# Two-layer trunk with feed-forward, recurrent, retention and attention mixing

A Trainium2 kernel in Tile, and a series of changes to it. Each change is traced through the code, then its result is given.

Each layer runs a feed-forward block, a mixer block and a second feed-forward block over 640 tokens, with the residual kept in the eight `x` tiles. The mixer consists of generators (`branch`, `lru`, `dproj`, `dvalues`, `retention`, `qkv`, `qktr`, attention and `down`), and the letters of `ORDER` advance one generator by one step each. Most weights arrive by DMA, are split into high and low halves in "wide" tiles, and are handed out by `take()` in the order that `plan` derives from the same `ORDER`; `mm3` multiplies the halves in three products. Activations live in `NSLOT` "w" slots, weights and softmax rows in `NWIDE` wide slots, and matmul results in PSUM tags S and M, whose counts `banks` sets. The framework derives every wait from the accesses to each tile, and a slot is taken at a tile's first write and freed after its last reader.

## The inputs

The reference program's inputs, by name, type and shape:

~~~text
x_prompt: float32 [1, 128, 1024]
x_sample: float32 [1, 512, 1024]
cache_a_k: float32 [1, 2, 256, 2, 64]
cache_a_v: float32 [1, 2, 256, 2, 64]
cache_b_k: float32 [1, 2, 256, 2, 64]
cache_b_v: float32 [1, 2, 256, 2, 64]
state_c: float32 [1, 2, 2, 256]
state_d: float32 [1, 2, 2, 4, 64, 64]
c: float32 [1, 1024]
c_ctx: float32 [1024]
norm1_g: float32 [2, 1024]
norm2_g: float32 [2, 1024]
norm3_g: float32 [2, 1024]
w_mod: float32 [2, 1024, 9216]
b_mod: float32 [2, 9216]
ffn1_wg: float32 [2, 1024, 2816]
ffn1_wu: float32 [2, 1024, 2816]
ffn1_wd: float32 [2, 2816, 1024]
ffn2_wg: float32 [2, 1024, 2816]
ffn2_wu: float32 [2, 1024, 2816]
ffn2_wd: float32 [2, 2816, 1024]
w_in: float32 [2, 1024, 2560]
w_out: float32 [2, 1024, 1024]
a_qn: float32 [2, 64]
a_kn: float32 [2, 64]
a_sink: float32 [2, 4]
b_qn: float32 [2, 64]
b_kn: float32 [2, 64]
c_conv_w: float32 [2, 4, 256]
c_conv_b: float32 [2, 256]
c_wa: float32 [2, 2, 4, 64, 64]
c_ba: float32 [2, 2, 256]
c_wx: float32 [2, 2, 4, 64, 64]
c_bx: float32 [2, 2, 256]
c_lambda: float32 [2, 2, 256]
d_theta: float32 [2, 2, 4]
d_norm_g: float32 [2, 256]
~~~

## The kernel

This version passes the check below. Parts that the changes do not touch are left out, as marked.

~~~python
import concourse.bass as bass
import concourse.tile as tile
from concourse import mybir
F32 = mybir.dt.float32
F32R = mybir.dt.float32r
BF = mybir.dt.bfloat16
AF = mybir.ActivationFunctionType
OP = mybir.AluOpType
AX = mybir.AxisListType.X
L = 2
T = 640
CTX = 128
KC = 8
FF = 22
PARTS = ((0, 4), (4, 8), (8, 12), (12, 16), (16, 19), (19, 22))
PLAIN = ((5, 4), (4, 3))
ONPOOL = (1, 1)
SUMS = (2, 1)
CONSTS = 4
NMOD = ((48, 40), (40, 0))
AHEAD = 2
DEEP = 7
TICKS = (3.0, 0.3, 0.8, 1.0)
HALF = ((320, 640), (0, 320))
ROWS = (slice(0, 64), slice(64, 128))
EPS = 1e-6
SLOT = 648
NSLOT = 41
NTHIN = 14
NALT = 5
NWIDE = 15
NLAST = (6, 3)
LEAD = 1
APART = (0, 6, 7)
SUM_AT = 50
BC_AT = 80
SUM1 = 1
BC1 = 4
ORDER = (
    "CaCCCCvLvrLarvvvLLLbsLvpLrprbrssrqsrsrLsptrsLpppqLp|spqtpqLsptqpqpqtq!mqmqmqMmqMmuMmcMmMmuMmMmcMmuMm"
    "cMmMmuMmMmcMmMmcMmMmcMnMncMMnNncNnNncNnNncNnNncNnNncNnNncNnNncNnNncNnNncNNNN",) * L
def segs(a, b):
    out = []
    if a < CTX:
        out.append((a, min(b, CTX), 1))
    if b > CTX:
        out.append((max(a, CTX), b, 0))
    return out
def trunk(tc, A, O):
    nc = tc.nc
    V, S, G, PE, D = nc.vector, nc.scalar, nc.gpsimd, nc.tensor, nc.sync
    from contextlib import ExitStack, nullcontext
    with ExitStack() as es:
        cp = es.enter_context(tc.tile_pool(name="const", bufs=1))
        lp = es.enter_context(tc.tile_pool(name="layer", bufs=1))
        wp = es.enter_context(tc.tile_pool(name="work", bufs=NSLOT))
        pp = es.enter_context(tc.tile_pool(name="wide", bufs=NWIDE))
        sm = es.enter_context(tc.tile_pool(name="small", bufs=4))
        psum = {}
        def banks(two, one):
            if psum:
                psum["cm"].__exit__(None, None, None)
            psum["cm"] = tc.tile_pool(name="psum", bufs=1, space=bass.MemoryType.PSUM, reuse_waits="tile")
# ... lines 64 to 66 left out
        def other():
            if alt:
                alt["cm"].__exit__(None, None, None)
            alt["cm"] = tc.tile_pool(name="alt", bufs=1, reuse_waits="tile")
            alt.update(pool=alt["cm"].__enter__(), n=0)
        def slot(name, dt=F32, w=SLOT):
            return wp.tile([128, w], dt, tag="w", name=name)
        def thin(name, w):
            return alt["pool"].tile([128, w], F32, tag="t", name=name, bufs=NTHIN)
        def tslot(name):
# ... lines 77 to 79 left out
            return alt["pool"].tile([128, T], F32R, tag="T", name=name, bufs=NALT)
        def wide(name, w=1024, dt=F32):
            return pp.tile([128, w], dt, tag="wide", name=name)
        def small(name, w, p=128):
            return sm.tile([p, w], F32, tag=name, name=name)
        def psS(name):
            return psum["pool"].tile([128, 1024], F32, tag="S", name=name, bufs=psum["two"])
        def psM(name):
            return psum["pool"].tile([128, 512], F32, tag="M", name=name, bufs=psum["one"])
        def load(name, w, src=None, dt=F32, pool=None, p=128):
            t = (pool or cp).tile([p, w], dt, name=name, tag=name)
            D.dma_start(out=t, in_=A[name] if src is None else src)
            return t
        def bcast(name, w, off=0, pool=None, tag=None):
            t = (pool or cp).tile([128, w], F32, name=tag or name, tag=tag or name)
# ... lines 95 to 101 left out
        x = [cp.tile([128, T], F32, name=f"x{d}") for d in range(KC)]
# ... lines 103 to 108 left out
        ng32 = cp.tile([128, L * 24], F32, name="ng32")
        nb1 = cp.tile([128, KC], F32, name="nb1")
        ones = cp.tile([128, 1], F32, name="ones")
        V.memset(ones, 1.0)
        neghalf = cp.tile([128, 16], F32, name="neghalf")
# ... lines 114 to 120 left out
        def fetch(upto):
            while state["raw"] <= min(upto, len(raws) - 1):
# ... lines 123 to 132 left out
                state["raw"] += 1
        def parts(src, n):
            if n <= 512:
                t = wide("wp", dt=F32R)
                hi, lo = t[:, :n], t[:, 512:512 + n]
            else:
                hi, lo = wide("whi", dt=F32R)[:, :n], wide("wlo", dt=F32R)[:, :n]
            def go():
                S.activation(hi, src, AF.Copy)
                V.tensor_sub(lo, src, hi.bitcast(F32))
            if state["hold"] is None:
                go()
            else:
                state["hold"].append(go)
            return hi, lo
        def take(ahead=2, deep=0):
            i = state["taken"]
            state["taken"] += 1
            while state["ready"] <= min(i + ahead, len(items) - 1):
                r, make = items[state["ready"]]
                fetch(r)
                fetched[state["ready"]] = make()
                state["ready"] += 1
            fetch(items[min(i + ahead + deep, len(items) - 1)][0])
            return fetched.pop(i)
# ... lines 158 to 166 left out
        def seven(gate, up):
# ... lines 168 to 171 left out
            def a11():
                st["g"] = tiles.pop(r - 1)
                return parts(st["g"][:, :512], 512)
# ... lines 175 to 179 left out
            def s2():
                V.tensor_sub(st["s"][:, 512:], st["s"][:, :512], st["g"][:, :512])
                return parts(st["s"][:, 512:], 512)
            def s4():
                st["s4"] = wide("ws")
                V.tensor_sub(st["s4"][:, :512], st["g"][:, 512:], st["s"][:, 512:])
                return parts(st["s4"][:, :512], 512)
            def s3():
                V.tensor_sub(st["s4"][:, 512:], st["g"][:, :512], st["u"][:, :512])
                return parts(st["s4"][:, 512:], 512)
            items.append((r - 1, a11))
            for make in (s1, s2, s4, s3, lambda: parts(st["g"][:, 512:], 512), lambda: parts(st["u"][:, 512:], 512)):
                items.append((r, make))
        def plan():
            for l in range(L):
                ffn_units(l, 0)
                own = {"C": {0: 3, 1: 4, 3: 5}, "a": {0: 6, 1: 7}, "b": {0: 8, 1: 9}}
                own = {t: {i: [(A["wint"][l, c], 1024)] for i, c in v.items()} for t, v in own.items()}
                own["v"] = {0: [(A["wdv"][l, h], 1024) for h in range(2)]}
                for t, m in (("p", 0), ("q", 1)):
                    own[t] = {6 * i: [(A["wqkv"][l, m, 2 * i + h], 1024) for h in range(2)] for i in range(2)}
                own["c"] = {4 * h: [(A["wocd"][l, h], 1024)] for h in range(4)}
                for c in range(3):
                    plain(A["wint"][l, c], 1024)
                done = {}
                for t in ORDER[l]:
                    i = done.get(t, 0)
                    done[t] = i + 1
                    for u in own.get(t, {}).get(i, ()):
                        plain(*u)
                for h in range(4):
                    plain(A["woab"][l, h], 1024)
                ffn_units(l, 1)
        def ffn_units(l, w):
            for k0, k1 in PARTS:
                for f in range(k0, k1):
                    gu = [A["wgu"][l, w, f, i] for i in range(2)]
                    if f < PLAIN[l][w]:
                        for ap in gu:
                            plain(ap, 1024)
                    else:
                        seven(*gu)
                n = (k1 - k0) * 128
                for d in range(0, KC, 2):
                    halved(A["wd"][l, w, d:d + 2, :, k0 * 128:k1 * 128].rearrange("d p n -> p d n"), n)
        plan()
        def mm3(out, wh, wl, xh, xl, first, last, more=False):
            PE.matmul(out, wh, xh, start=first, stop=False, skip_group_check=more)
            PE.matmul(out, wh, xl, start=False, stop=False, skip_group_check=more)
            mark["pe"] = PE.matmul(out, wl, xh, start=False, stop=last, skip_group_check=more)
        def split(src, name, w=T):
            h = slot(name + "h", F32R, w)
            l = slot(name + "l", F32R, w)
            S.activation(h, src, AF.Copy)
            V.tensor_sub(l, src, h.bitcast(F32))
            return h, l
# ... lines 236 to 243 left out
        def mod_until(key):
            while key not in modt:
                mod_step()
# ... lines 247 to 254 left out
        def mod_row(l, g, k, c):
            if (l, g) not in modraw:
                modraw[(l, g)] = sm.tile([128, 2, KC], F32, tag="modraw", name="modraw", bufs=3)
# ... lines 258 to 298 left out
        def mod_post(l, g, k0, k1, raw=None):
            if k0 == 0:
                modfin[(l, g)] = cp.tile([128, 2, KC], F32, name=f"mod{g}", tag=f"mod{g}", bufs=1)
# ... lines 302 to 359 left out
        def norm_t(half, k, sc, t=None):
# ... lines 361 to 366 left out
            return t
        def norm_h(half, k, h, t, sh, keep=False):
            a, b = HALF[half]
            if k not in h:
# ... lines 371 to 403 left out
        def quarters(h, q):
# ... lines 405 to 410 left out
            return {"11": [cut(h[j], one) for j in range(4)], "21": [cut(h[j + 4], one) for j in range(4)],
                    "22": [cut(h[j + 4], two) for j in range(4)], "t1": [cut(q["t12"][j], one) for j in range(4)],
                    "t2": [cut(q["t12"][j], two) for j in range(4)], "t4": [cut(h[j], two) for j in range(4)],
                    "t3": [cut(q["t3"][j // 2], (one, two)[j % 2]) for j in range(4)]}
        def gemm(out, unit, xs, a, b, off=0, nk=KC, ks=None, base=0):
            wh, wl = unit
            for k in range(nk) if ks is None else ks:
                w0 = off + k * 128
                xh, xl = xs[k]
                mm3(out[:, a - base:b - base], wh[:, w0:w0 + 128], wl[:, w0:w0 + 128], xh[:, a:b], xl[:, a:b], k == 0, k == nk - 1)
        def first(l, n):
            h = {}
            hf = {}
# ... lines 424 to 481 left out
        def ffn(l, w, nxt, nmod):
# ... lines 483 to 500 left out
            def strassen(q):
                X = psS("x")[:, :320]
                Y = psM("y")[:, :320]
                Z = psM("z")[:, :320]
# ... lines 505 to 534 left out
            for pi, (k0, k1) in enumerate(PARTS):
# ... lines 536 to 577 left out
                for _ in down(KC, 1, k1 - k0, hid, range(k0, k1), gate, end and nxt, n=NLAST[0]):
                    if not end:
                        tick(2)
        def down(nd, per, nk, xs, ks, gate, final=False, halves=False, n=0):
            def evac(d, pv, a, b, base=0):
                for s0, s1, c in segs(a, b):
                    V.scalar_tensor_tensor(x[d][:, s0:s1], pv[:, s0 - base:s1 - base], gate[:, c, d:d + 1], x[d][:, s0:s1],
                                           OP.mult, OP.add)
                if final:
                    sumsq(d, a, b, APART)
            last = nd - n if final else nd
            xl = [xs[k] for k in ks]
            for d in range(last):
                if d % per == 0:
                    u = take() if per > 1 else take(AHEAD, DEEP)
                off = (d % per) * nk * 128
                if halves:
                    if psum["two"] == 3:
                        pt = psS("dn")[:, 192:832]
                    for a, b in HALF:
                        pv, base = (pt, 0) if psum["two"] == 3 else (psM("dn"), a)
                        gemm(pv, u, xl, a, b, off=off, nk=nk, base=base)
                        evac(d, pv, a, b, base)
                        yield
                    continue
                pv = psS("dn")[:, 192:832]
                for a, b in HALF:
                    gemm(pv, u, xl, a, b, off=off, nk=nk)
                evac(d, pv, 0, T)
                yield
            if final:
                us = []
                for d in range(last, nd):
                    if d % per == 0 or per == 1:
                        u = take(1)
                    us.append(u)
                at = 0
                for half, (a, b) in enumerate(HALF):
                    for i in range(n):
                        pv = psS("dn")[:, :320]
                        for k in range(nk):
                            gemm(pv, us[i], xl, a, b, off=((last + i) % per) * nk * 128, nk=nk, ks=(k,), base=a)
                            if half == 1:
                                at += 1
                                if at == SUM_AT * n * nk // 100:
                                    norm_sum(0)
                                if at == BC_AT * n * nk // 100:
                                    norm_bcast(0)
                        evac(last + i, pv, a, b, a)
                yield
        C = {}
        def mixer_consts():
            rcos = load("rcos", 256)
            rsin = load("rsin", 256)
            masks = load("masks", 256, dt=BF)
            idb = cp.tile([128, 128], BF, name="idb")
            V.tensor_copy(idb, idn)
            blk2 = load("blk2", 2)
            ccol = load("ccol", L * 40)
            scol = load("scol", 2)
            sink = bcast("sink", L * 4)
            negsink = cp.tile([128, L * 4], F32, name="negsink")
            V.tensor_scalar(negsink, sink, -1.0, None, OP.mult)
            stc = cp.tile([128, L, 2, 2], F32, name="stc")
            temps = wide("temps")
            used = [0]
            def tiny(name, w):
                if name in ("lru_n", "lru_p", "lg", "nlg", "kdec", "dgain8"):
                    return cp.tile([128, w], F32, name=name)
                used[0] += w
                return temps[:, used[0] - w:used[0]]
            def atanh2(z, w, nm):
                z2 = tiny(nm + "z2", w)
                V.tensor_mul(z2, z, z)
                r = tiny(nm + "r", w)
                V.memset(r, 2.0 / 17.0)
                for k in range(7, -1, -1):
                    V.tensor_mul(r, r, z2)
                    V.tensor_scalar(r, r, 2.0 / (2 * k + 1), None, OP.add)
                V.tensor_mul(r, r, z)
                return r
            yield
            ebase = tiny("ebase", 24)
            V.memset(ebase, 2.718281828459045)
            lam = ccol[:, 28 * L:32 * L]
# ... lines 663 to 704 left out
            V.tensor_mul(lg_s, lg_s, lg_m)
            V.tensor_scalar(lg_m, lg_m, -1.0, 1.0, OP.mult, OP.add)
            V.tensor_mul(lg_l, lg_l, lg_m)
            lg = tiny("lg", wl_)
            V.tensor_sub(lg, lg_l, lg_s)
            nlg = tiny("nlg", wl_)
            V.tensor_scalar(nlg, lg, -1.0, None, OP.mult)
            yield
            kd_x = tiny("kd_x", 8 * L)
            for l in range(L):
                V.tensor_scalar(kd_x[:, 8 * l:8 * l + 4], lg[:, 12 * l:12 * l + 4], scol[:, 1:2], None, OP.mult)
                V.tensor_scalar(kd_x[:, 8 * l + 4:8 * l + 8], lg[:, 12 * l + 4:12 * l + 8], scol[:, 0:1], None, OP.mult)
            kdec = tiny("kdec", 8 * L)
            G.tensor_tensor(kdec, ebase[:, :8 * L], kd_x, op=OP.pow)
            dgain = ccol[:, 38 * L:40 * L]
            dgain8 = tiny("dgain8", 2 * L)
            V.tensor_scalar(dgain8, dgain, 8.0, None, OP.mult)
            C.update(rcos=rcos, rsin=rsin, masks=masks, idb=idb, blk2=blk2, ccol=ccol, sink=sink, negsink=negsink, stc=stc, lru_n=lru_n, lru_p=lru_p, lg=lg, nlg=nlg, kdec=kdec, dgain8=dgain8)
        def mixers(l):
            rcos, rsin, masks, idb, blk2, ccol, sink, negsink, stc, lru_n, lru_p, lg, nlg, kdec, dgain8 = [C[n] for n in "rcos rsin masks idb blk2 ccol sink negsink stc lru_n lru_p lg nlg kdec dgain8".split()]
            cc = ccol
            CW = lambda j, c: cc[:, l * 10 + c * 5 + j:l * 10 + c * 5 + j + 1]
            o1 = 10 * L
            BA = lambda d, c: cc[:, o1 + l * 4 + d * 2 + c:o1 + l * 4 + d * 2 + c + 1]
            o2 = 14 * L
            BX = lambda d, c: cc[:, o2 + l * 4 + d * 2 + c:o2 + l * 4 + d * 2 + c + 1]
            o3 = 18 * L
            H0 = lambda d, c: cc[:, o3 + l * 4 + d * 2 + c:o3 + l * 4 + d * 2 + c + 1]
            o4 = 22 * L
            DG = lambda c: dgain8[:, l * 2 + c:l * 2 + c + 1]
            SN = lambda d, c: lru_n[:, l * 4 + d * 2 + c:l * 4 + d * 2 + c + 1]
            SPc = lambda d, c: lru_p[:, l * 4 + d * 2 + c:l * 4 + d * 2 + c + 1]
            wg = wide("wg", 1024).rearrange("p (a b) -> p a b", a=8)
            D.dma_start(out=wg, in_=A["wgate"][l])
            s0 = lp.tile([128, 2, 2, 64], F32, name="s0")
            D.dma_start(out=s0, in_=A["s0"][l])
            mixed = {}
            other()
            h, (v0, v1, vcx), _ = first(l, 1)
            sg = []
            for v in (v0, v1):
                t = slot("sg", F32, T)
                S.activation(t, v, AF.Silu)
                sg.append(t)
            def tchunk(name):
                u = take()
                v = psS(name)[:, 192:832]
                for a, b in HALF:
                    gemm(v, u, h, a, b)
                return v
            ys = []
            def conv(v, c):
                xp = slot("xp")
                G.memset(xp[:, 0:2], 0.0)
                G.memset(xp[:, 130:133], 0.0)
                G.memset(xp[:, 645:646], 0.0)
                S.activation(xp[:, 2:130], v[:, 0:128], AF.Copy)
                S.activation(xp[:, 133:645], v[:, 128:640], AF.Copy)
                y = slot("y")
                V.tensor_scalar(y[:, :643], xp[:, 2:645], CW(2, c), CW(4, c), OP.mult, OP.add)
                for j in (0, 1, 3):
                    V.scalar_tensor_tensor(y[:, :643], xp[:, j:j + 643], CW(j, c), y[:, :643], OP.mult, OP.add)
                ys.append(y)
            conv(vcx, 0)
            act = {}
            def gates(c):
                y = ys[c]
                out = []
                for d in range(2):
                    for ax in range(2):
                        p = psS("gate")[:, 190:833]
                        wgt = wg[:, (d * 2 + ax) * 2 + c, :]
                        PE.matmul(p[:, 0:322], wgt, y[:, 0:322], start=True, stop=True)
                        PE.matmul(p[:, 322:643], wgt, y[:, 322:643], start=True, stop=True)
                        t = slot("ri")
                        act["sig"] = S.activation(t[:, :643], p, AF.Sigmoid, bias=BA(d, c) if ax == 0 else BX(d, c))
                        out.append(t)
                return out
            def gelu_in(v):
                x2 = slot("x2", F32, T)
                cy = slot("cy", F32, T)
                S.activation(x2, v, AF.Square)
                S.activation(cy, v, AF.Copy)
                V.tensor_scalar(x2, x2, 0.044715, 1.0, OP.mult, OP.add)
                G.tensor_mul(x2, x2, cy)
                return x2, cy
            cys, gts = [], []
            def branch():
                conv(tchunk("cx"), 1)
                yield
                for c in range(2):
                    cys.append(gelu_in(tchunk("cy")))
                    yield
                    gts.append(gates(c))
                    yield
            def behind(name):
                return tc.issue_after(act[name].ins) if name in act else nullcontext()
            def lru():
                hs = {}
                for c in range(2):
                    for d in range(2):
                        r, i = gts[c][2 * d], gts[c][2 * d + 1]
                        G.tensor_mul(i[:, :643], i[:, :643], ys[c][:, :643])
                        a = slot("a")
                        with behind("sig"):
                            S.activation(a[:, :643], r[:, :643], AF.Exp, scale=SN(d, c))
                            act["tanh"] = S.activation(r[:, :643], r[:, :643], AF.Tanh, scale=SPc(d, c))
                        a2 = slot("a2")
                        G.tensor_mul(a2[:, :643], a[:, :643], a[:, :643])
                        V.scalar_tensor_tensor(r[:, :643], a2[:, :643], 1.0, r[:, :643], OP.add, OP.mult)
                        hs[c, d] = (r, i, a)
                        yield
                    x2, cy = cys[c]
                    with behind("tanh"):
                        act["tanh"] = S.activation(x2, x2, AF.Tanh, scale=0.7978845608028654)
                    V.scalar_tensor_tensor(x2, x2, 1.0, cy, OP.add, OP.mult)
                with behind("tanh"):
                    for c in range(2):
                        for d in range(2):
                            r, i, a = hs[c, d]
                            act["sqrt"] = S.activation(r[:, :643], r[:, :643], AF.Sqrt)
                yield
                for c in range(2):
                    for d in range(2):
                        r, i, a = hs[c, d]
                        G.tensor_mul(i[:, :643], i[:, :643], r[:, :643])
                        if d == 0:
                            V.tensor_tensor_scan(r[:, 0:128], a[:, 0:128], i[:, 0:128], 0.0, OP.mult, OP.add)
                            V.tensor_tensor_scan(r[:, 131:643], a[:, 131:643], i[:, 131:643], H0(d, c), OP.mult, OP.add)
                            V.tensor_copy(stc[:, l, 0, c:c + 1], r[:, 127:128])
                        else:
                            for s0_, s1_, ini in ((0, 128, 0.0), (131, 643, H0(d, c))):
                                V.tensor_tensor_scan(r[:, s0_:s1_][:, ::-1], a[:, s0_:s1_][:, ::-1],
                                                     i[:, s0_:s1_][:, ::-1], ini, OP.mult, OP.add)
                            V.tensor_copy(stc[:, l, 1, c:c + 1], r[:, 0:1])
                        yield
                    rf, rb = hs[c, 0][0], hs[c, 1][0]
                    G.tensor_add(rf[:, 0:128], rf[:, 0:128], rb[:, 0:128])
                    G.tensor_add(rf[:, 131:643], rf[:, 131:643], rb[:, 131:643])
                    g = cys[c][0]
                    V.scalar_tensor_tensor(g[:, 0:128], g[:, 0:128], 0.5, rf[:, 0:128], OP.mult, OP.mult)
                    V.scalar_tensor_tensor(g[:, 128:640], g[:, 128:640], 0.5, rf[:, 131:643], OP.mult, OP.mult)
                    mixed[4 + c] = split(g, "mx")
                    yield
            qT, kT, qd, kc, dvn = {}, {}, {}, {}, {}
            def dproj(c):
                t1 = slot("t1", F32, 512)
                tsrc = A["t1"]
                D.dma_start(out=t1, in_=bass.AP(tensor=tsrc.tensor, offset=tsrc.offset, ap=[[0, 128], [1, 512]]))
                v = tchunk("dq")
                e = []
                for d in range(2):
                    t = slot("ed", F32, 512)
                    with behind("sqrt" if "sqrt" in act else "sig"):
                        act["tanh"] = S.activation(t, t1, AF.Exp, scale=lg[:, 12 * l + 8 + d * 2 + c:12 * l + 8 + d * 2 + c + 1])
                    e.append(t)
                qT[c] = split(v, "dq")
                V.tensor_mul(e[0], e[0], v[:, 128:640])
                t = slot("qdb", F32, 512)
                V.tensor_mul(t, e[1][:, ::-1], v[:, 128:640])
                qd[c] = (e[0], t)
                yield
                v = tchunk("dk")
                kh, kl = slot("dkh", F32R, T), slot("dkl", F32R, T)
                S.activation(kh, v, AF.Copy, scale=0.125)
                V.scalar_tensor_tensor(kl, v, 0.125, kh.bitcast(F32), OP.mult, OP.subtract)
                kT[c] = (kh, kl)
                kc[c] = thin("kc", 128)
                S.activation(kc[c], v[:, 0:128], AF.Copy, scale=0.125)
                yield
            def dvalues():
                us = [take(2), take(1)]
                for c in range(2):
                    dvn[c] = slot("dvn", F32, T)
                yield
                for b in range(5):
                    p = nat_block(us, b, 4, 256)
                    for c in range(2):
                        S.activation(dvn[c][:, b * 128:b * 128 + 128], p[:, c * 128:c * 128 + 128], AF.Copy)
                    yield
# ... lines 885 to 895 left out
            def retention(c):
# ... lines 897 to 920 left out
                def scores(j):
                    p = psS("rs")
                    for hh in range(2):
                        r0 = slice(hh * 64, hh * 64 + 64)
                        ks = slice(128 + j * 128, 256 + j * 128)
                        mm3(p[:, hh * 512:hh * 512 + 512], kh[r0, ks], kl[r0, ks], qh[r0, 128:640], ql[r0, 128:640],
                            True, True)
                    pm = []
                    for hh in range(2):
                        t = slot("pm", F32, 512)
                        V.tensor_mul(t, p[:, hh * 512:hh * 512 + 512], tts[hh][:, 384 - 128 * j:896 - 128 * j])
                        pm.append(t)
                    return pm
# ... lines 934 to 989 left out
                for b in range(5):
                    for hh in range(2):
                        PE.matmul(pb[hh * 64:hh * 64 + 64, b * 128:b * 128 + 128],
                                  rr[:, 2 * b + hh:2 * b + hh + 1].to_broadcast([128, 64]), idn, start=True, stop=True)
                V.scalar_tensor_tensor(ob, ob, DG(c), pb[:, :640], OP.mult, OP.mult)
                G.tensor_mul(ob, ob, sg[c])
                mixed[6 + c] = split(ob, "mx")
                yield
            att = {}
            def qkv(m):
                gain = slot("gain", F32, 384)
                gsrc = A["gain"]
                D.dma_start(out=gain, in_=bass.AP(tensor=gsrc.tensor, offset=gsrc.offset + l * 768 + m * 384,
                                                  ap=[[0, 128], [1, 384]]))
                V.tensor_scalar(gain, gain, 8.0, None, OP.mult)
                vn = slot("vn", F32, T)
                qs, ks = [], []
                att[m] = (qs, ks, vn)
                ready = trs.setdefault(m, [])
                def tr(tiles, blocks, chunks):
                    t0, n = blocks[0] * 128, len(blocks) * 128
                    c = slice(t0, t0 + n)
                    if len(chunks) == 1 and not ks:
                        ks.extend((slot("kkh", F32R, T), slot("kkl", F32R, T)) for _ in ROWS)
                    if len(chunks) == 2 and not qs:
                        qs.extend([slot("q2", F32R, T) for _ in ROWS] for _ in range(2))
                    for i_ in range(2):
                        p = psM("tr")
                        for i, b in enumerate(blocks):
                            PE.transpose(p[:, i * 128:i * 128 + 128], tiles[b][:, i_ * 128:i_ * 128 + 128], idn)
                        if len(chunks) == 1:
                            hi, lo = ks[i_]
                            S.activation(hi[:, c], p[:, :n], AF.Copy)
                            V.tensor_sub(lo[:, c], p[:, :n], hi[:, c].bitcast(F32))
                        else:
                            for kv in range(2):
                                t, r, o = qs[i_][kv], ROWS[kv], ROWS[1 - kv]
                                S.activation(t[r, c], p[r, :n], AF.Copy)
                                V.tensor_sub(t[o, c], p[r, :n], t[r, c].bitcast(F32))
                for pas in range(2):
                    nh, chunks, g0 = ((2, (2,), 256), (4, (0, 1), 0))[pas]
                    nw = nh * 64
                    us = [take(2), take(1)]
                    yield
                    tiles = {}
                    for b in range(5):
                        p = nat_block(us, b, 4, 256)
                        sq = thin("qsq", 256)
                        q = thin("q", 256)
                        S.activation(q[:, :nw], p[:, :nw], AF.Copy)
                        S.activation(sq[:, :nw], p[:, :nw], AF.Square)
                        if pas == 0:
                            S.activation(vn[:, b * 128:b * 128 + 128], p[:, 128:256], AF.Copy)
                        ss = small("qss", 4)
                        V.tensor_reduce(ss[:, :nh], sq[:, :nw].rearrange("p (h d) -> p h d", h=nh), AX, OP.add)
                        V.tensor_scalar(ss[:, :nh], ss[:, :nh], 64.0 * EPS, None, OP.add)
                        rr = small("qrr", 4)
# ... lines 1047 to 1051 left out
                        if b == 0:
                            if pas == 0:
                                D.dma_start(out=O["kv"][l, 2 * m], in_=q[:, 0:128])
                                D.dma_start(out=O["kv"][l, 2 * m + 1], in_=vn[:, 0:128])
                        else:
                            n = b - 1
                            r = thin("r", 256)
                            r4 = r[:, :nw].rearrange("p (h a d) -> p h a d", h=nh, a=4)
                            q4 = q[:, :nw].rearrange("p (h a d) -> p h a d", h=nh, a=4)
                            sn = rsin[:, n * 64:n * 64 + 64].rearrange("p (a d) -> p a d", a=4)
                            for a in range(2):
                                V.tensor_mul(r4[:, :, a::2, :], q4[:, :, 1 - a::2, :],
                                             sn[:, None, a::2, :].to_broadcast([128, nh, 2, 16]))
                            cs = rcos[:, None, n * 64:n * 64 + 64].to_broadcast([128, nh, 64])
                            G.tensor_mul(q3, q3, cs)
                            if pas == 1:
                                V.tensor_add(q, q, r)
                        if pas == 0:
                            twice = thin("qq", 256)
                            q4, r4 = (t[:, :128].rearrange("p (h d) -> p h d", h=2)[:, :, None, :].to_broadcast([128, 2, 2, 64])
                                      for t in (q, q if b == 0 else r))
                            out = twice.rearrange("p (h c d) -> p h c d", h=2, c=2)
                            if b == 0:
                                S.activation(out, q4, AF.Copy)
                            else:
                                V.tensor_add(out, q4, r4)
                            q = twice
                        tiles[b] = q
                        if b == 0:
                            ready.append(lambda t=tiles, c=chunks: tr(t, (0,), c))
                        if b == 4:
                            ready.append(lambda t=tiles, c=chunks: tr(t, (1, 2, 3, 4), c))
                        yield
            trs = {}
            def qktr(m):
                for i in range(4):
                    trs[m][i]()
                    yield
            cache = {}
            def load_cache():
                cache["k"] = []
                for kv in range(2):
                    ck = wide("ck", 512)
                    for r in ROWS:
                        D.dma_start(out=ck[r], in_=A["ck"][l][ROWS[kv]])
                    cache["k"].append(parts(ck, 512))
                cv = slot("cv", F32, 512)
                D.dma_start(out=cv, in_=A["cv"][l])
                cache["v"] = cv
            def attention(m):
                qs, ks, vn = att[m]
                cv = cache["v"]
                for g in range(2):
                    if (2 * m + g) not in mixed:
                        mixed[2 * m + g] = (slot("mxh", F32R, T), slot("mxl", F32R, T))
                items = []
                for b in range(5):
                    for g in range(2):
                        for kv in range(2):
                            items.append((b, g, kv))
                def scores(b, g, kv):
                    q2 = qs[g][kv][:, b * 128:b * 128 + 128]
                    def mm2(out, keys, c, last=True):
                        PE.matmul(out, q2, keys[0][:, c], start=True, stop=False)
                        PE.matmul(out, q2, keys[1][:, c], start=False, stop=last)
                    p = psS("sc")
                    if b == 0:
                        mm2(p[:, 512:640], ks[kv], slice(0, 128))
                        lo, hi = 512, 640
                        vs = [vn[:, 0:128]]
                    else:
                        n = b - 1
                        mm2(p[:, 256:512], cache["k"][kv], slice(m * 256, m * 256 + 256))
                        n0, n1 = (max(0, n - 1), min(4, n + 2)) if m == 0 else (0, 4)
                        w = (n1 - n0) * 128
                        k0 = 128 + n0 * 128
                        band = [(n - 1, 0), (n + 1, 1)] if m == 0 else []
                        band = [(j, i) for j, i in band if n0 <= j < n1]
                        mm2(p[:, 512:512 + w], ks[kv], slice(k0, k0 + w), not band)
                        for e, (j, i) in enumerate(band):
                            c0 = 512 + (j - n0) * 128
                            PE.matmul(p[:, c0:c0 + 128], idb, masks[:, i * 128:i * 128 + 128], start=False,
                                      stop=e == len(band) - 1)
                        lo, hi = 256, 512 + w
                        vs = [cv[:, m * 256 + i * 128:m * 256 + i * 128 + 128] for i in range(2)]
                        vs += [vn[:, 128 + j * 128:256 + j * 128] for j in range(n0, n1)]
                    w = hi - lo
                    mx = small("mx", 1)
                    V.tensor_reduce(mx, p[:, lo:hi], AX, OP.max)
                    nm = small("nm", 1)
                    if m == 0:
                        si = l * 4 + g * 2 + kv
                        V.tensor_scalar(nm, mx, -0.125, negsink[:, si:si + 1], OP.mult, OP.min)
                    else:
                        V.tensor_scalar(nm, mx, -0.125, None, OP.mult)
                    P = wide("P", 768)
                    sums = small("sum", 1)
                    S.activation(P[:, :w], p[:, lo:hi], AF.Exp, bias=nm, scale=0.125, accum_out=sums)
                    if m == 0:
                        es_ = small("esink", 1)
                        S.activation(es_, sink[:, si:si + 1], AF.Exp, bias=nm)
                        V.tensor_add(sums, sums, es_)
                    rc = small("rc", 1)
                    V.reciprocal(rc, sums)
                    V.tensor_scalar(P[:, :w], P[:, :w], rc, None, OP.mult)
                    return P, w, vs
                def trans(P, w):
# ... lines 1159 to 1166 left out
                    return t
                def pv(b, g, pts, vs):
                    o = psM("ao")
                    nb = len(vs)
# ... lines 1171 to 1179 left out
                def ahead():
                    for it in items:
                        q.append(scores(*it))
                        yield
                def behind():
                    pts = {}
                    ready = None
                    for b, g, kv in items:
                        P, w, vs = q.pop(0)
                        pts[kv] = trans(P, w)
                        if ready:
                            pv(*ready)
                            ready = None
                        if kv == 1:
                            ready = (b, g, (pts[0], pts[1]), vs)
                            pts = {}
                        yield
                    pv(*ready)
                    yield
                return ahead(), behind()
            attm = {}
            def att_step(m, i):
                if m not in attm:
                    attm[m] = attention(m)
                yield from attm[m][i]
            mod_until((l, 5))
            g2 = modt[(l, 5)]
            streams = {"C": branch(), "L": lru(), "a": dproj(0), "b": dproj(1), "v": dvalues(),
                       "r": retention(0), "s": retention(1), "p": qkv(0), "q": qkv(1), "t": qktr(0), "u": qktr(1),
                       "m": att_step(0, 0), "M": att_step(0, 1), "n": att_step(1, 0), "N": att_step(1, 1),
                       "c": down(KC, 2, 4, mixed, (4, 5, 6, 7), g2, halves=True)}
            for t in ORDER[l]:
                if t == "!":
                    load_cache()
                elif t == "|":
                    banks(2, 4)
                else:
                    next(streams[t])
            for g in streams.values():
                assert next(g, None) is None
            banks(3, 2)
            for _ in down(KC, 2, 4, mixed, (0, 1, 2, 3), g2, True, n=NLAST[1]):
                pass
        mod_load(0)
# ... lines 1224 to 1250 left out
def _layout(inp):
# ... lines 1252 to 1264 left out
    def cols(w):
        l, k, n = w.shape
        return w.reshape(l, 8, 128, n // 128, 128).transpose(0, 3, 2, 1, 4).reshape(l, n // 128, 128, 1024)
# ... lines 1268 to 1274 left out
    def dn(w):
        return w.reshape(L, 22, 128, 8, 128).transpose(0, 3, 2, 1, 4).reshape(L, 8, 128, 22 * 128)
    a["wd"] = asc(np.stack([dn(g["ffn1_wd"]), dn(g["ffn2_wd"])], 1))
    w = g["w_in"]
    cw = cols(w)
    base = {"cx": 8, "cy": 10, "dq": 12, "dk": 14, "dv": 16, "dg": 18}
    order = [base["dg"], base["dg"] + 1, base["cx"], base["cx"] + 1, base["cy"], base["cy"] + 1,
             base["dq"], base["dk"], base["dq"] + 1, base["dk"] + 1]
    a["wint"] = asc(cw[:, order])
    def nat(cols_, kper):
        m = w[:, :, cols_]
        n = m.shape[-1]
        return m.reshape(L, 8 // kper, kper, 128, n).transpose(0, 1, 3, 2, 4).reshape(L, 8 // kper, 128, kper * n)
    hp = np.concatenate([np.arange(64) + 64 * hd for hd in (0, 2, 1, 3)])
    a["wqkv"] = asc(np.stack([np.concatenate([nat(np.arange(o + 256, o + 512), 4), nat(o + hp, 4)], 1)
                              for o in (0, 512)], 1))
    a["wdv"] = asc(nat(np.arange(base["dv"] * 128, base["dv"] * 128 + 256), 4))
    wo = g["w_out"]
    rows = np.concatenate([hp, 256 + hp, np.arange(512, 1024)])
    wo = wo[:, rows].reshape(L, 8, 128, 8, 128)
    for nm, ks, per in (("wocd", (4, 5, 6, 7), 2), ("woab", (0, 1, 2, 3), 2)):
        v = wo[:, list(ks)].reshape(L, len(ks), 128, 8 // per, per, 128)
        a[nm] = asc(v.transpose(0, 3, 2, 4, 1, 5).reshape(L, 8 // per, 128, 1024))
    half = 32
    inv = (1.0 / (np.float32(10000.0) ** (np.arange(0, half, 2, dtype=f) / f(half)))).astype(f)
    row = np.repeat(np.arange(8), 64).astype(f)
    col = np.tile(np.arange(64), 8).astype(f)
# ... lines 1302 to 1320 left out
    def pc(v):
        return v.reshape(-1, 128).T
# ... lines 1323 to 1342 left out
    a["gain"] = asc(np.stack([np.concatenate([np.tile(g[p + "_qn"], (1, 4)), np.tile(g[p + "_kn"], (1, 2))], 1)
# ... lines 1344 to 1349 left out
_OUTS = {"y": (8, 128, 640), "kv": (L, 4, 128, 128), "stc": (128, L, 2, 2), "std": (L, 2, 64, 256)}
def kernel(**inputs):
# ... lines 1352 to 1356 left out
    A = {k[3:]: nc.dram_tensor(k, v.shape, mybir.dt.from_np(v.dtype), kind="ExternalInput").ap()
         for k, v in arrays.items()}
    O = {k: nc.dram_tensor("out_" + k, s, F32, kind="ExternalOutput").ap() for k, s in _OUTS.items()}
# ... lines 1360 to 1371 left out
~~~

## The check

Each version is built for the chip and then run in the instruction-level simulator with its race detector on. The run must end, and the outputs must be finite and agree with the reference within bounds. A version can fail by a data race (a PSUM bank conflict among them), a semaphore race, a deadlock, NaN or inf, wrong values, a read of memory that it has not written, or a refusal by the build. The simulator fills memory that was never written with NaN and refuses most reads of bytes that still belong to an earlier tile. Tile gives a tile its slot at its first write; tiles of one tag take their slots in the order in which the code first writes them, while other ready work may be reordered; a deadlock over slots is found when the kernel is built.

## Change 1, to the kernel above

~~~diff
--- before.py
+++ after.py
@@ -37,8 +37,8 @@
 SUM1 = 1
 BC1 = 4
 ORDER = (
-    "CaCCCCvLvrLarvvvLLLbsLvpLrprbrssrqsrsrLsptrsLpppqLp|spqtpqLsptqpqpqtq!mqmqmqMmqMmuMmcMmMmuMmMmcMmuMm"
-    "cMmMmuMmMmcMmMmcMmMmcMnMncMMnNncNnNncNnNncNnNncNnNncNnNncNnNncNnNncNnNncNNNN",) * L
+    "CaCCCCvLvrLarvvvLLLbsLvpLrprbrssrqsrsrLsptrsLpppqLp|!sputpLsptcqpcmccpMmqMmmcqtMmMmmqmMMmmqMqMcmcqMm"
+    "MuqmmqqccMMMmmmucMmMnnnuNcNNnnNnMNnnMNNmMncNncnnNNcnnNnNmnNNNMnNnNNnMccnMNNN",) * L
 def segs(a, b):
     out = []
     if a < CTX:
@@ -1091,10 +1091,10 @@
             def load_cache():
                 cache["k"] = []
                 for kv in range(2):
-                    ck = wide("ck", 512)
+                    ck = slot("ck", F32, 512)
                     for r in ROWS:
                         D.dma_start(out=ck[r], in_=A["ck"][l][ROWS[kv]])
-                    cache["k"].append(parts(ck, 512))
+                    cache["k"].append(split(ck, "ck", 512))
                 cv = slot("cv", F32, 512)
                 D.dma_start(out=cv, in_=A["cv"][l])
                 cache["v"] = cv
~~~

The change replaces the tail of `ORDER`, runs `load_cache` right after the bank switch, and moves `ck` and its split halves from wide tiles to "w" slots. Two things are to be checked: whether the "w" tiles live at any point of the new order fit in `NSLOT`, and whether each `m`, `n`, `u` and `c` step comes after the steps that produce what it reads.

At the ninth `s`, `h` holds 16 "w" slots, because later `q` steps still project it. Both `gain` and both `vn` tiles are live (4), and `!` has left two split pairs and `cv` (5). The early `u` runs `ks.extend` for `m = 1`, so there are 8 `kkh` and `kkl` tiles. `mixed[4]`, `mixed[5]` and `mixed[6]` hold 6. With `ob`, the source of `mixed[6 + c] = split(ob, "mx")`, that makes 40, and the `mxh` of this split is the 41st. Its `mxl` finds no slot.

`ob` waits for the subtraction that writes `mxl`. The `q2` tiles of the third `t` queue behind `mxl`, so no attention step frees `vn`, key or cache tiles. Of the four M banks, that `t` keeps two and the first two `c` steps, which need `mixed[7]`, keep two. The third `c` gets none, and the last `p`, behind it, never frees its `gain`.

The step order holds: the second `q` precedes `u`, the fourth `t` the fifth `m`, the fourth `u` the fifth `n`, and the ninth `s` the first `c`. The circle over slots remains.

Verdict: it deadlocks.

Result: the version deadlocked.

~~~text
DeadlockException: Deadlock detected!
Tile mxl_7013 (needed by I-7015, InstTensorTensor from kernel.py::234) is waiting for a slot of tag 'w' of pool 'work' (bufs=41); all of that tag's slots are held by ckh_6857, ckh_6864, ckl_6858, ckl_6865, cv_6868, gain_6282, gain_6486, hh_5335, hh_5341, hh_5347, hh_5353, hh_5359, hh_5365, hh_5371, hh_5375, hl_5336, hl_5342, hl_5348, hl_5354, hl_5360, hl_5366, hl_5372, hl_5376, kkh_6618, kkh_6620, kkh_6924, kkh_6926, kkl_6619, kkl_6621, kkl_6925, kkl_6927, mxh_6557, mxh_6643, mxh_6995, mxh_7012, mxl_6558, mxl_6644, mxl_6996, ro_6573, vn_6285, vn_6489.
Tile dn_7218 (needed by I-7219, InstMatmult from kernel.py::227) is waiting for a slot of tag 'M' of pool 'psum' (bufs=4); all of that tag's slots are held by dn_7085, dn_7183, tr_7061, tr_7067.
[cut]
~~~

## Change 2, to the kernel above

~~~diff
--- before.py
+++ after.py
@@ -37,8 +37,8 @@
 SUM1 = 1
 BC1 = 4
 ORDER = (
-    "CaCCCCvLvrLarvvvLLLbsLvpLrprbrssrqsrsrLsptrsLpppqLp|spqtpqLsptqpqpqtq!mqmqmqMmqMmuMmcMmMmuMmMmcMmuMm"
-    "cMmMmuMmMmcMmMmcMmMmcMnMncMMnNncNnNncNnNncNnNncNnNncNnNncNnNncNnNncNnNncNNNN",) * L
+    "CavLCCLrLvavsvLrLvrLbgbLpvrrpsssrqsrsLrptLLgsprppq|pLspqqtpsptppqqqq!mqtmqmqmMMmmqMMmMMMmuummMccummM"
+    "mMmmcmMcMuMcmmMMmMMnnNmMncMnMNncnNNnMNnNcNncNnNnncNNnNcnNNncnnnNncNnNNNcccNN",) * L
 def segs(a, b):
     out = []
     if a < CTX:
@@ -193,7 +193,7 @@
         def plan():
             for l in range(L):
                 ffn_units(l, 0)
-                own = {"C": {0: 3, 1: 4, 3: 5}, "a": {0: 6, 1: 7}, "b": {0: 8, 1: 9}}
+                own = {"C": {1: 3}, "a": {0: 4, 1: 5}, "b": {0: 6, 1: 7}, "g": {0: 8, 1: 9}}
                 own = {t: {i: [(A["wint"][l, c], 1024)] for i, c in v.items()} for t, v in own.items()}
                 own["v"] = {0: [(A["wdv"][l, h], 1024) for h in range(2)]}
                 for t, m in (("p", 0), ("q", 1)):
@@ -642,7 +642,7 @@
             temps = wide("temps")
             used = [0]
             def tiny(name, w):
-                if name in ("lru_n", "lru_p", "lg", "nlg", "kdec", "dgain8"):
+                if name in ("lru_n", "lru_p", "lg", "nlg", "kdec", "dgain4"):
                     return cp.tile([128, w], F32, name=name)
                 used[0] += w
                 return temps[:, used[0] - w:used[0]]
@@ -740,12 +740,8 @@
             D.dma_start(out=s0, in_=A["s0"][l])
             mixed = {}
             other()
-            h, (v0, v1, vcx), _ = first(l, 1)
+            h, firsts, _ = first(l, 1)
             sg = []
-            for v in (v0, v1):
-                t = slot("sg", F32, T)
-                S.activation(t, v, AF.Silu)
-                sg.append(t)
             def tchunk(name):
                 u = take()
                 v = psS(name)[:, 192:832]
@@ -765,7 +761,8 @@
                 for j in (0, 1, 3):
                     V.scalar_tensor_tensor(y[:, :643], xp[:, j:j + 643], CW(j, c), y[:, :643], OP.mult, OP.add)
                 ys.append(y)
-            conv(vcx, 0)
+            for c in range(2):
+                conv(firsts[c], c)
             act = {}
             def gates(c):
                 y = ys[c]
@@ -788,14 +785,22 @@
                 V.tensor_scalar(x2, x2, 0.044715, 1.0, OP.mult, OP.add)
                 G.tensor_mul(x2, x2, cy)
                 return x2, cy
-            cys, gts = [], []
+            cys, gts = [gelu_in(firsts[2])], []
             def branch():
-                conv(tchunk("cx"), 1)
-                yield
-                for c in range(2):
-                    cys.append(gelu_in(tchunk("cy")))
-                    yield
-                    gts.append(gates(c))
+                gts.append(gates(0))
+                yield
+                cys.append(gelu_in(tchunk("cy")))
+                yield
+                gts.append(gates(1))
+                yield
+            def dgate():
+                for _ in range(2):
+                    v = tchunk("dg")
+                    t = slot("sg", F32, T)
+                    with behind("sqrt"):
+                        S.activation(t, v, AF.Tanh, scale=0.5)
+                    V.scalar_tensor_tensor(t, t, 1.0, v, OP.add, OP.mult)
+                    sg.append(t)
                     yield
             def behind(name):
                 return tc.issue_after(act[name].ins) if name in act else nullcontext()
@@ -1100,7 +1105,6 @@
                 cache["v"] = cv
             def attention(m):
                 qs, ks, vn = att[m]
-                cv = cache["v"]
                 for g in range(2):
                     if (2 * m + g) not in mixed:
                         mixed[2 * m + g] = (slot("mxh", F32R, T), slot("mxl", F32R, T))
@@ -1133,7 +1137,7 @@
                             PE.matmul(p[:, c0:c0 + 128], idb, masks[:, i * 128:i * 128 + 128], start=False,
                                       stop=e == len(band) - 1)
                         lo, hi = 256, 512 + w
-                        vs = [cv[:, m * 256 + i * 128:m * 256 + i * 128 + 128] for i in range(2)]
+                        vs = [cache["v"][:, m * 256 + i * 128:m * 256 + i * 128 + 128] for i in range(2)]
                         vs += [vn[:, 128 + j * 128:256 + j * 128] for j in range(n0, n1)]
                     w = hi - lo
                     mx = small("mx", 1)
@@ -1204,7 +1208,7 @@
                 yield from attm[m][i]
             mod_until((l, 5))
             g2 = modt[(l, 5)]
-            streams = {"C": branch(), "L": lru(), "a": dproj(0), "b": dproj(1), "v": dvalues(),
+            streams = {"C": branch(), "L": lru(), "a": dproj(0), "g": dgate(), "b": dproj(1), "v": dvalues(),
                        "r": retention(0), "s": retention(1), "p": qkv(0), "q": qkv(1), "t": qktr(0), "u": qktr(1),
                        "m": att_step(0, 0), "M": att_step(0, 1), "n": att_step(1, 0), "N": att_step(1, 1),
                        "c": down(KC, 2, 4, mixed, (4, 5, 6, 7), g2, halves=True)}
@@ -1278,8 +1282,8 @@
     w = g["w_in"]
     cw = cols(w)
     base = {"cx": 8, "cy": 10, "dq": 12, "dk": 14, "dv": 16, "dg": 18}
-    order = [base["dg"], base["dg"] + 1, base["cx"], base["cx"] + 1, base["cy"], base["cy"] + 1,
-             base["dq"], base["dk"], base["dq"] + 1, base["dk"] + 1]
+    order = [base["cx"], base["cx"] + 1, base["cy"], base["cy"] + 1,
+             base["dq"], base["dk"], base["dq"] + 1, base["dk"] + 1, base["dg"], base["dg"] + 1]
     a["wint"] = asc(cw[:, order])
     def nat(cols_, kper):
         m = w[:, :, cols_]
~~~

The change moves the two gate chunks out of `first` into a `dgate` stream that builds `sg` from Tanh, and reorders `wint`, `own` and `ORDER` accordingly. Two things are to be checked: whether each `take()` returns the chunk its caller expects under the new `wint` order, and whether `dgain8` has a storage place and factor that suit the new `sg`.

`plan` walks `ORDER[l]`, and the streams call `take()` in that same order. `order` now begins cx, cx, cy, so the three units planned ahead give `conv(firsts[c], c)` and `gelu_in(firsts[2])` their inputs. Index 3 is the second cy, and `"C": {1: 3}` ties it to the second `C` step, which calls `tchunk("cy")`. Indices 4 and 5 are dq and dk for `a`, 6 and 7 the same for `b`, 8 and 9 the gates for `g`. Each caller gets its chunk.

`tiny` no longer lists `dgain8`, so its columns come from `temps`. `used[0]` only grows and a tile lives until its last reader, so the stored value survives.

The factor is another matter. `sg` was silu(v). Now tanh(v/2) + 1 equals 2·sigmoid(v), so `V.scalar_tensor_tensor(t, t, 1.0, v, OP.add, OP.mult)` leaves 2·silu(v). `dgain8` is still 8.0 times `dgain`, and `ob` is multiplied by `DG(c)` and then by `sg[c]`. `mixed[6]` and `mixed[7]` come out doubled, `c` adds their gated projection to `x`, and the rest of the run reads that `x`.

Verdict: it gives wrong values.

Result: the version gave wrong values.

~~~text
output 0 (1, 128, 1024): relative error 7.715e-01 (under 2e-2 is asked for); farthest at (0, 106, 24): 173.18421936035156 for -15.010231018066406
output 1 (1, 512, 1024): relative error 7.782e-01 (under 2e-2 is asked for); farthest at (0, 452, 915): 268.62579345703125 for 45.90632247924805
output 2 (1, 2, 128, 2, 64): relative error 2.894e-01 (under 2e-2 is asked for); farthest at (0, 1, 127, 0, 31): 13.931869506835938 for -3.3399596214294434
output 3 (1, 2, 128, 2, 64): relative error 2.855e-01 (under 2e-2 is asked for); farthest at (0, 1, 74, 1, 54): -0.7106809616088867 for -2.805683135986328
output 4 (1, 2, 128, 2, 64): relative error 2.871e-01 (under 2e-2 is asked for); farthest at (0, 1, 17, 0, 18): -20.38140106201172 for -6.527304172515869
[cut]
~~~

## Change 3, to the kernel above

~~~diff
--- before.py
+++ after.py
@@ -37,8 +37,8 @@
 SUM1 = 1
 BC1 = 4
 ORDER = (
-    "CaCCCCvLvrLarvvvLLLbsLvpLrprbrssrqsrsrLsptrsLpppqLp|spqtpqLsptqpqpqtq!mqmqmqMmqMmuMmcMmMmuMmMmcMmuMm"
-    "cMmMmuMmMmcMmMmcMmMmcMnMncMMnNncNnNncNnNncNnNncNnNncNnNncNnNncNnNncNnNncNNNN",) * L
+    "CaCCCCvLvrLarvvvLLLbsLvpLrprbrssrqsrsrLsptrsLpppqLp|spqtpqLsptqpqpqtq!mqmmqMmqMmMmqMmMmuMmcMmuMmMmcM"
+    "mMmuMmcMmuMmMmcMmMmcMnMnMMncNnNncNnNncNnNncNnNncNnNnNncNnNncNnNncNnNnNNcNcNc",) * L
 def segs(a, b):
     out = []
     if a < CTX:
@@ -1064,18 +1064,7 @@
                                              sn[:, None, a::2, :].to_broadcast([128, nh, 2, 16]))
                             cs = rcos[:, None, n * 64:n * 64 + 64].to_broadcast([128, nh, 64])
                             G.tensor_mul(q3, q3, cs)
-                            if pas == 1:
-                                V.tensor_add(q, q, r)
-                        if pas == 0:
-                            twice = thin("qq", 256)
-                            q4, r4 = (t[:, :128].rearrange("p (h d) -> p h d", h=2)[:, :, None, :].to_broadcast([128, 2, 2, 64])
-                                      for t in (q, q if b == 0 else r))
-                            out = twice.rearrange("p (h c d) -> p h c d", h=2, c=2)
-                            if b == 0:
-                                S.activation(out, q4, AF.Copy)
-                            else:
-                                V.tensor_add(out, q4, r4)
-                            q = twice
+                            V.tensor_add(q[:, :nw], q[:, :nw], r[:, :nw])
                         tiles[b] = q
                         if b == 0:
                             ready.append(lambda t=tiles, c=chunks: tr(t, (0,), c))
~~~

The change drops the `twice` tile, so that the key pass of `qkv` adds the rotary terms in `q` and hands `q` itself to `tr`, and replaces the tail of `ORDER`. Two things are to be checked: whether every `m` and `n` step follows the `tr` calls whose output it reads, and whether every column of `tiles[b]` that `tr` transposes has been written.

One `t` stands before `|`, and `spqt`, `spt` and `qpqpqt` bring the other three before `!`. The first `m` comes after `!`, so its queries, keys and cache have been produced. The twelfth `q` precedes the first `u`, and the fourth `u` precedes the first `n`. The step order holds.

In the key pass `nh` is 2 and `nw` is 128. `q = thin("q", 256)` has 256 columns, but the copy into `q[:, :nw]` and the new `V.tensor_add(q[:, :nw], q[:, :nw], r[:, :nw])` stop at column 127. The dropped `twice` had all 256 written. `tr` still loops `for i_ in range(2)` and transposes `tiles[b][:, i_ * 128:i_ * 128 + 128]`. At the first `t`, block 0, `i_` = 1 reads columns 128 to 255, a 128 by 128 block that this tile never wrote. The simulator holds NaN there, and the transpose carries it into the 128 columns of the `tr` tile that it writes.

A second fault would hurt a chip too: `i_` = 0 puts two different key heads in one tile, while `q2` stacks the high and low halves of one query head. The transpose comes before any score, so the NaN is met first.

Verdict: it produces NaN or inf.

Result: the version produced NaN or inf.

~~~text
NonfiniteError: tr_6623 has 16384 nan elements, 100%
~~~

## Change 4, to the kernel above

~~~diff
--- before.py
+++ after.py
@@ -37,8 +37,8 @@
 SUM1 = 1
 BC1 = 4
 ORDER = (
-    "CaCCCCvLvrLarvvvLLLbsLvpLrprbrssrqsrsrLsptrsLpppqLp|spqtpqLsptqpqpqtq!mqmqmqMmqMmuMmcMmMmuMmMmcMmuMm"
-    "cMmMmuMmMmcMmMmcMmMmcMnMncMMnNncNnNncNnNncNnNncNnNncNnNncNnNncNnNncNnNncNNNN",) * L
+    "CaCCCCvLvrLarvvvLLLbsLvpLrprbrssrqsrsrLsptrsLpppqLp|sptpLspt!cqpcmuccpMmqMmmcqtMmMmmqmMMmmqMqMcmcqMm"
+    "MuqmmqqccMMMmmmucMmMnnnuNcNNnnNnMNnnMNNmMncNncnnNNcnnNnNmnNNNMnNnNNnMccnMNNN",) * L
 def segs(a, b):
     out = []
     if a < CTX:
@@ -1091,10 +1091,10 @@
             def load_cache():
                 cache["k"] = []
                 for kv in range(2):
-                    ck = wide("ck", 512)
+                    ck = slot("ck", F32, 512)
                     for r in ROWS:
                         D.dma_start(out=ck[r], in_=A["ck"][l][ROWS[kv]])
-                    cache["k"].append(parts(ck, 512))
+                    cache["k"].append(split(ck, "ck", 512))
                 cv = slot("cv", F32, 512)
                 D.dma_start(out=cv, in_=A["cv"][l])
                 cache["v"] = cv
~~~

The change moves `ck` and its split halves from wide tiles to "w" slots, and replaces the tail of `ORDER` so that `load_cache`, attention and `c` steps start while `qkv(1)` is unfinished. Two things are to be checked: whether every `tr` closure is appended before `qktr` calls it, and whether the "w" tiles live while `h` is still needed fit in `NSLOT`.

`qkv` appends a closure at steps 2, 6, 8 and 12. The second `t` follows the eighth `p`, the third the tenth and the fourth the twelfth. The first `u` follows the third `q`, the second the ninth, and the last two the twelfth. Every closure exists when it is called.

At the first `u`, `h` holds 16 "w" slots, since `q` has nine steps left. The two `vn` take 2, the cache halves and `cv` 5, the key tiles of `m = 0` 4, its `q2` 4, `mixed[4]` to `mixed[7]` 8 and the `gain` of `qkv(1)` 1: 40, once the twelfth `p` has ended the other `gain`. `u` needs four more. The first `kkh` takes the 41st and its `kkl` waits.

The two `tr` banks of that `u` stay held. The third and fifth `M` call `pv`, whose `o = psM("ao")` tiles drain into `mixed[0]` and `mixed[1]`, which queue behind `kkl`. That is four of four M banks. The `q` blocks after the sixth `M` get no bank, so `h` and `gain` are never released, and `kkl` waits on them.

Verdict: it deadlocks.

Result: the version deadlocked.

~~~text
DeadlockException: Deadlock detected!
Tile kkl_7207 (needed by I-7213, InstTensorTensor from kernel.py::1023) is waiting for a slot of tag 'w' of pool 'work' (bufs=41); all of that tag's slots are held by ckh_7048, ckh_7055, ckl_7049, ckl_7056, cv_7059, gain_6486, hh_5335, hh_5341, hh_5347, hh_5353, hh_5359, hh_5365, hh_5371, hh_5375, hl_5336, hl_5342, hl_5348, hl_5354, hl_5360, hl_5366, hl_5372, hl_5376, kkh_6618, kkh_6620, kkh_7206, kkl_6619, kkl_6621, mxh_6557, mxh_6643, mxh_6967, mxh_6984, mxl_6558, mxl_6644, mxl_6968, mxl_6985, q2_7029, q2_7030, q2_7031, q2_7032, vn_6285, vn_6489.
Tile sc_7749 (needed by I-7750, InstMatmult from kernel.py::1115) is waiting for a slot of tag 'S' of pool 'psum' (bufs=2); all of that tag's slots are held by sc_7623, sc_7643.
[cut]
~~~
